# A change to a kernel

A Trainium2 kernel in Tile. Each change is traced through the code before it is run; then its result is given, and at the end why.

## The inputs

From the reference program:

~~~python
D_MODEL = 1024
BATCH = 1
SEQ = 1024
DEPTH = 1
DEC_BATCH = 1
DEC_SEQ = 64
PAST_LEN = 1024
CHUNK = 64
N_PREV_CHUNKS = 8
BAND_PAST = N_PREV_CHUNKS * CHUNK
BAND = BAND_PAST + CHUNK
HEAD_DIM = 64
H_A = 8
H_B = 8
WIDTH_A = H_A * HEAD_DIM
WIDTH_B = H_B * HEAD_DIM
MIX_WIDTH = WIDTH_A + WIDTH_B
IN_COLS = 3 * WIDTH_A + 3 * WIDTH_B + H_B
REL_CLIP = 128
Q_BLOCK = 128
N_MEM = 256
H_M = 4
HEAD_DIM_M = D_MODEL // H_M
D_FF = 2816
CONV_W = 3
EPS = 1e-6
kernel_name = "hybrid_chunk_band_fox_stream_step"
_drawn_inputs = setup_inputs
def setup_inputs(seed: int = 0) -> dict:
    key = jax.random.key(seed)
    ks = jax.random.split(key, 32)
    f32 = jnp.float32
    L = DEPTH
    la = min(BAND_PAST, PAST_LEN)
    def nrm(k, shape, scale=1.0):
        return jax.random.normal(k, shape, f32) * scale
    def gain(k, shape):
        return 1.0 + 0.1 * nrm(k, shape)
    return {
        'x_prompt': nrm(ks[0], (BATCH, SEQ, D_MODEL)),
        'x_sample': nrm(ks[1], (DEC_BATCH, DEC_SEQ, D_MODEL)),
        'cache_a_k': nrm(ks[2], (L, DEC_BATCH, la, H_A, HEAD_DIM)),
        'cache_a_v': nrm(ks[3], (L, DEC_BATCH, la, H_A, HEAD_DIM)),
        'cache_b_k': nrm(ks[4], (L, DEC_BATCH, PAST_LEN, H_B, HEAD_DIM)),
        'cache_b_v': nrm(ks[5], (L, DEC_BATCH, PAST_LEN, H_B, HEAD_DIM)),
        'cache_b_logf': jax.nn.log_sigmoid(3.0 + nrm(ks[6], (L, DEC_BATCH, PAST_LEN, H_B))),
        'cache_mem_k': nrm(ks[7], (L, DEC_BATCH, N_MEM, H_M, HEAD_DIM_M)),
        'cache_mem_v': nrm(ks[8], (L, DEC_BATCH, N_MEM, H_M, HEAD_DIM_M)),
        'state_conv': nrm(ks[9], (L, DEC_BATCH, CONV_W - 1, D_FF)),
        'mem_prompt': nrm(ks[10], (BATCH, N_MEM, D_MODEL)),
        'w_in': nrm(ks[11], (L, D_MODEL, IN_COLS), D_MODEL ** -0.5),
        'b_f': 3.0 + 0.1 * nrm(ks[12], (L, H_B)),
        'g_qa': gain(ks[13], (L, HEAD_DIM)),
        'g_ka': gain(ks[14], (L, HEAD_DIM)),
        'rel_bias': nrm(ks[15], (L, H_A, 2 * REL_CLIP + 1), 0.1),
        'g_qb': gain(ks[16], (L, HEAD_DIM)),
        'g_kb': gain(ks[17], (L, HEAD_DIM)),
        'w_o': nrm(ks[18], (L, MIX_WIDTH, D_MODEL), MIX_WIDTH ** -0.5),
        'g_norm1': gain(ks[19], (L, D_MODEL)),
        'g_norm2': gain(ks[20], (L, D_MODEL)),
        'g_mem': gain(ks[21], (L, D_MODEL)),
        'w_mq': nrm(ks[22], (L, D_MODEL, D_MODEL), D_MODEL ** -0.5),
        'w_mkv': nrm(ks[23], (L, D_MODEL, 2 * D_MODEL), D_MODEL ** -0.5),
        'g_mq': gain(ks[24], (L, HEAD_DIM_M)),
        'g_mk': gain(ks[25], (L, HEAD_DIM_M)),
        'w_mo': nrm(ks[26], (L, D_MODEL, D_MODEL), D_MODEL ** -0.5),
        'g_norm3': gain(ks[27], (L, D_MODEL)),
        'w_up': nrm(ks[28], (L, D_MODEL, 2 * D_FF), D_MODEL ** -0.5),
        'w_conv': nrm(ks[29], (L, CONV_W, D_FF), CONV_W ** -0.5),
        'b_conv': nrm(ks[30], (L, D_FF), 0.02),
        'w_down': nrm(ks[31], (L, D_FF, D_MODEL), D_FF ** -0.5),
    }
def setup_inputs(seed=0):
    import zlib
    import numpy as np
    out = dict(_drawn_inputs(seed))
    spreads = {}
    factors = {'cache_b_logf': 2.864,
     'g_qa': 7.228,
     'rel_bias': 8.0,
     'g_norm2': 4.99,
     'g_mq': 4.36,
     'b_conv': 5.477}
    for name, (base, spread) in spreads.items():
        noise = np.random.default_rng([zlib.crc32(name.encode()), seed]).standard_normal(out[name].shape)
        drawn = base * np.exp(spread * noise) if base else spread * noise
        out[name] = __import__('jax').numpy.asarray(drawn.astype(out[name].dtype))
    for name, factor in factors.items():
        out[name] = (out[name] * factor).astype(out[name].dtype)
    return out
~~~

## The kernel

This version passes the check below. Parts that the changes do not touch are left out, as marked.

~~~python
from contextlib import ExitStack
import concourse.bass as bass
import concourse.tile as tile
from concourse import mybir
from concourse._compat import with_exitstack
F32 = mybir.dt.float32
F32R = mybir.dt.float32r
ACT = mybir.ActivationFunctionType
ALU = mybir.AluOpType
AX = mybir.AxisListType
PSUM = bass.MemoryType.PSUM
DRAM = bass.MemoryType.DRAM
P = 128
T = 1024
S = 64
N = T + S
D = 1024
KT = 8
# ... lines 19 to 22 left out
SLOW = 7
LEFT = (4, 5, 6, 8)
PER = (4, 6, 7, 8, 6, 5, 6, 0, 0)
STAGE = 10
WARM = 20
EPS = 1e-6
# ... lines 29 to 32 left out
H, Q = N // 2, N // 4
ROWS = (0, 4, 1, 5, 2, 6, 3, 7)
NG = NF // 2
@with_exitstack
def hybrid_step(ctx: ExitStack, tc: tile.TileContext, i: dict, o: dict):
    nc = tc.nc
    act, dve, pool, pe = nc.scalar, nc.vector, nc.gpsimd, nc.tensor
    def f32(ap):
        return ap.bitcast(F32)
    act.preload_act_table_set("natural_log_exp_and_others")
    const = ctx.enter_context(tc.tile_pool(name="const", bufs=1, side="left"))
    dram = ctx.enter_context(tc.tile_pool(name="dram", bufs=1, space=DRAM))
# ... lines 45 to 48 left out
    gcol = const.tile([P, 4, KT], F32, name="gcol")
    mhalf = const.tile([P, 4], F32, name="mhalf")
    dve.memset(mhalf, -0.5)
    gk = const.tile([P, 2, 64], F32, name="gk")
    gd = const.tile([P, 2, 2], F32, name="gd")
    bfb = const.tile([P, 8], F32, name="bfb")
# ... lines 55 to 61 stand in the diff
        y = pl.tile([rows, n], F32, name="rsq_y", bufs=3)
        a = pl.tile([rows, n], F32, name="rsq_a", bufs=3)
        act.activation(y, ms, ACT.Ln)
        act.activation(y, y, ACT.Exp, scale=-0.5)
        dve.tensor_tensor(a, ms, y, op=ALU.mult)
        dve.scalar_tensor_tensor(a, a, -0.5, y, op0=ALU.mult, op1=ALU.mult)
        dve.scalar_tensor_tensor(out, a, 1.5, y, op0=ALU.add, op1=ALU.mult)
    small = ctx.enter_context(tc.tile_pool(name="small", bufs=1, side="left"))
    rstd1 = small.tile([P, 9], F32, name="rstd1")
    eps1 = small.tile([P, 9], F32, name="eps1")
    ssq = small.tile([P, 9], F32, name="ssq")
    flog = small.tile([P, 9, 8], F32, name="flog")
    ctok = small.tile([P, NT, 8], F32, name="ctok")
    stok = small.tile([P, 4], F32, name="stok")
# ... lines 76 to 81 stand in the diff
    wk = right.enter_context(tc.tile_pool(name="wk", bufs=1, side="right"))
    heads = ExitStack()
    wa = heads.enter_context(tc.tile_pool(name="wa", bufs=1, side="right"))
    def bank(tag):
        return ps.tile([P, 512], F32, name=tag, bufs=1 if tag in ("tq", "O") else 2)
    left = ExitStack()
    xp = left.enter_context(tc.tile_pool(name="xp", bufs=1, side="left"))
    weights = ExitStack()
    wp = weights.enter_context(tc.tile_pool(name="wp", bufs=1, side="left"))
# ... lines 91 to 93 left out
    def x_part(a, k, t0, n):
        return x2[a, t0 // 256][k // 4][:, k % 4, t0 % 256:t0 % 256 + n]
    xs = xp.tile([P, KT, 2, S], F32R, name="xs")
    def load_w(p, k):
        nw = 392 if p == 0 else 384
        raw = wp.tile([P, 392], F32, name="wraw", bufs=4)
        nc.sync.dma_start(raw[:, :nw], i["w0"][k] if p == 0 else i["w1"][p - 1, k])
        return raw
    def split_w(p, k, raw):
        nw = 392 if p == 0 else 384
        hi = wp.tile([P, 392], F32R, name="whi", bufs=12)
        lo = wp.tile([P, 392], F32R, name="wlo", bufs=12)
        act.copy(hi[:, :nw], raw[:, :nw])
# ... lines 107 to 117 stand in the diff
            xn = wk.tile([P, N], F32, name="s", bufs=4)
            nc.sync.dma_start(xn[:, :D], i["mem"][t * P:(t + 1) * P])
            act.activation(xn[:, :D], xn[:, :D], ACT.Square, scale=1.0 / 32, accum_out=msum[:, t:t + 1])
        dve.tensor_scalar(msum, msum, EPS, None, op0=ALU.add)
        rsq(wk, msum, rmem, 2)
        dve.tensor_scalar(emem, msum, EPS, None, op0=ALU.mult)
    xns = {}
    def load_stats(t):
        rows = P if t < NT else S
        xn = xns[t] = wk.tile([P, N], F32, name="s", bufs=4)
        nc.sync.dma_start(xn[:rows, :D], i["xn"][t * P:t * P + rows])
    def stats(t):
        rows = P if t < NT else S
        if t not in xns:
            load_stats(t)
        xn = xns.pop(t)
        act.activation(xn[:rows, :D], xn[:rows, :D], ACT.Square, scale=1.0 / 32, accum_out=ssq[:rows, t:t + 1])
    def stats_end(t0, t1):
        ms = wk.tile([P, 9], F32, name="ms1", bufs=2)
        n = t1 - t0
        dve.tensor_scalar(ms[:, :n], ssq[:, t0:t1], EPS, None, op0=ALU.add)
# ... lines 139 to 208 stand in the diff
        dve.tensor_reduce(m[:rows], sq[:rows].rearrange("p (h d) -> p h d", h=4), axis=AX.X, op=ALU.add)
        qk = wa.tile([P, 4, 2, 64], F32, name="qk", bufs=2)
        if kind == 0:
            pool.tensor_scalar(m[:rows], m[:rows], eps_ap, 1.0, op0=ALU.add, op1=ALU.mult)
            pool.tensor_tensor(r[:rows], m[:rows], mhalf[:rows, 0:4], op=ALU.pow)
            pool.tensor_tensor(qk[:rows], raw[:rows, :256].rearrange("p (h o d) -> p h o d", h=4, o=1).broadcast_to([rows, 4, 2, 64]),
                               r[:rows].rearrange("p (h o d) -> p h o d", o=1, d=1).broadcast_to([rows, 4, 2, 64]), op=ALU.mult)
        else:
            dve.tensor_scalar(m[:rows], m[:rows], eps_ap, None, op0=ALU.add)
            pool.tensor_tensor(r[:rows], m[:rows], mhalf[:rows, 0:4], op=ALU.pow)
            for h in range(4):
# ... lines 220 to 225 stand in the diff
        return qk, ko.rearrange("p h d -> p (h d)")
    def gained(*items, at_once=False):
        for n, (hi, lo, src, g, rows) in enumerate(items):
            if n == 0 or not at_once:
                for h, _, s, e, _ in items if at_once else items[n:n + 1]:
                    act.activation(h, s, ACT.Copy, scale=e)
            dve.scalar_tensor_tensor(lo, src[rows], g[rows], f32(hi[rows]), op0=ALU.mult, op1=ALU.subtract)
# ... lines 233 to 235 left out
    def weave(main, subs):
        j = 0
        for x, f in enumerate(main):
            f()
            while j * len(main) < len(subs) * (x + 1):
                subs[j]()
                j += 1
        for f in subs[j:]:
            f()
    def place(main, subs):
        for n, f in enumerate(main):
            f()
            for at, g in subs:
                if at == n:
                    g()
    def products(p, t):
        nw = 392 if p == 0 else 384
        pj = bank("pj")
        def one(n):
            k, (a, b) = n // 3, SPLIT[n % 3]
            pe.matmul(pj[:, :nw], x_part(a, k, t * P, P), wt[k][b][:, :nw], start=n == 0, stop=n == 3 * KT - 1)
        return pj, pieces(3 * KT, 3, one)
    def proj(p, t, pj):
# ... lines 259 to 261 left out
        raw = wa.tile([P, 256], F32, name="qkraw", bufs=2)
        act.copy(raw, pj[:, 0:256])
        sq = squares(pj[:, 0:256], P)
        vf = wa.tile([P, 2, 64], F32, name="vf", bufs=2)
        act.activation(vf.rearrange("p h d -> p (h d)"), pj[:, 256:384], ACT.Copy, scale=rstd1[:, t:t + 1])
        if p == 0:
            dve.scalar_tensor_tensor(flog[:, t], pj[:, 384:392], rstd1[:, t:t + 1], bfb, op0=ALU.mult, op1=ALU.add)
# ... lines 269 to 279 stand in the diff
            kind = p // 4
            gained((g.kh[:, :, c], g.kl[:, :, c], tq[:, 2:4], gd[:, kind, 1:2], ALL),
                   (g.q[:, :, c], g.q[64:, :, c], tq[:, 0:2], gd[:, kind, 0:1], LOWER), at_once=p == 0 and t < 4)
            vflat = vf.rearrange("p h d -> p (h d)")
            cols = slice((p % 4) * P, (p % 4) * P + P)
            if p >= 4:
                nc.sync.dma_start(o["bk"][t * P:(t + 1) * P, cols], kflat)
                nc.sync.dma_start(o["bv"][t * P:(t + 1) * P, cols], vflat)
            elif t >= 4:
                nc.sync.dma_start(o["ak"][(t - 4) * P:(t - 3) * P, cols], kflat)
                nc.sync.dma_start(o["av"][(t - 4) * P:(t - 3) * P, cols], vflat)
        return norm, turn
    def proj_sample(p, subs):
        nw = 392 if p == 0 else 384
        pj = bank("pj")
        def one(n):
            pe.matmul(pj[:, :nw], xs[:, n // 2].rearrange("p a t -> p (a t)"), wt[n // 2][n % 2][:, :nw], start=n == 0, stop=n == 2 * KT - 1)
        weave(pieces(2 * KT, 3, one), subs)
        sm = wa.tile([S, 392], F32, name="sm", bufs=1)
        act.copy(sm[:, :nw], pj[S:, :nw])
        dve.tensor_tensor(sm[:, :nw], pj[:S, :nw], sm[:, :nw], op=ALU.add)
        sq = squares(sm[:, 0:256], S)
        vf = wa.tile([P, 2, 64], F32, name="vf", bufs=2)
        act.activation(vf[:S].rearrange("p h d -> p (h d)"), sm[:, 256:384], ACT.Copy, scale=rstd1[:S, 8:9])
        if p == 0:
            dve.scalar_tensor_tensor(flog[:S, 8], sm[:, 384:392], rstd1[:S, 8:9], bfb[:S], op0=ALU.mult, op1=ALU.add)
        qk = ko = None
        def norm():
            nonlocal qk, ko
            qk, ko = qk_norm(p, sq, sm, eps1[:S, 8:9], S)
# ... lines 310 to 318 left out
    def forget():
# ... lines 320 to 338 left out
        def turned(c0):
# ... lines 340 to 342 left out
            tp = bank("tq").rearrange("p (a b) -> p a b", a=4)
# ... lines 344 to 350 left out
        def scan(n):
            nonlocal lt, cs
            cs = wk.tile([P, N], F32, name="s", bufs=4)
            if n == N:
                lt = wk.tile([P, N], F32, name="s", bufs=4)
                nc.sync.dma_start(lt[:8, 0:T], i["clogf"])
                dve.tensor_copy(lt[:8, T:N], ls)
            dve.tensor_tensor_scan(cs[:8, :n], lt[:8, :n], lt[:8, :n], 0.0, op0=ALU.add, op1=ALU.bypass)
            dve.tensor_scalar(lt[:8, :n], cs[:8, :n], -1.0, None, op0=ALU.mult)
            nc.sync.dma_start(negc if n == T else negs, lt[:8, :n])
        def back(n):
            tp = bank("tq").rearrange("p (a b) -> p a b", a=4)
            tf = tp.rearrange("p a b -> p (a b)")
            if n == T:
                for t in range(NT):
                    pe.transpose(tf[:, t * 8:t * 8 + 8], cs[:8, t * P:(t + 1) * P], ident[:8, :8])
                dve.tensor_copy(ctok.rearrange("p t h -> p (t h)"), tf[:, 0:64])
            else:
                pe.transpose(tf[:S, 0:8], cs[:8, T:N], ident[:8, :8])
                ev = tf[:S, 0:8].rearrange("p (q two) -> p q two", two=2)
# ... lines 371 to 378 stand in the diff
            if p < 4:
                t = wa.tile([P, T], F32, name="bias", bufs=2)[:, :640]
# ... lines 381 to 388 stand in the diff
                nc.sync.dma_start(t, negc[head:head + 1].broadcast_to([P, T]))
            bias[p, h] = t
    mixes = {}
    class Attn:
        def __init__(self, p, g, h):
            self.p, self.g, self.h = p, g, h
            self.lo = max(0, 2 * g - 4) if p < 4 else 0
# ... lines 396 to 398 left out
        def scores(self):
            self.s = {}
            return [lambda: self.score(0), lambda: self.score(1)]
        def score(self, j):
            p, g, h = self.p, self.g, self.h
            w0, t = self.window(j)
            n = (t - w0 + 1) * P
            s = wk.tile([P, N], F32, name="s", bufs=4)
            self.s[j] = s
            if p >= 4:
                head = 2 * (p - 4) + h
                pool.tensor_scalar(s[:, :n], bias[p, h][:, :n], ctok[:, t, head:head + 1], 1.0, op0=ALU.add, op1=ALU.mult)
                pool.affine_select(out=s[:, n - P:n], in_=s[:, n - P:n], compare_op=ALU.is_ge, fill=NEG, base=0,
                                   pattern=[[-1, P]], channel_multiplier=1)
                b = s[:, :n]
            else:
                b = bias[p, h][:, 640 - n:640]
            sp = ps.tile([P, 2, 512], F32, name="S", bufs=1).rearrange("p a b -> p (a b)")
            off = (w0 % 2) * P
            q = groups[p, g].q[:, h, j * P:(j + 1) * P]
            for kg in range(w0 // 2, t // 2 + 1):
                k0, k1 = max(w0, 2 * kg), min(t, 2 * kg + 1) + 1
                a = off + (k0 - w0) * P
                src = slice((k0 - 2 * kg) * P, (k1 - 2 * kg) * P)
                for m, kk in enumerate((groups[p, kg].kh, groups[p, kg].kl)):
                    pe.matmul(sp[:, a:a + (k1 - k0) * P], q, kk[:, h, src], start=m == 0, stop=m == 1)
            mx = wk.tile([P, 1], F32, name="mx", bufs=4)
            sm = wk.tile([P, 1], F32, name="ssum", bufs=4)
            dve.tensor_tensor_reduce(out=s[:, :n], in0=sp[:, off:off + n], in1=b, scale=-1.0, scalar=BIG,
                                     op0=ALU.add, op1=ALU.min, accum_out=mx)
            act.activation(s[:, :n], s[:, :n], ACT.Exp, bias=mx, scale=-1.0, accum_out=sm)
            dve.reciprocal(sm, sm)
            if j or p < 4:
                pool.tensor_scalar(s[:, :n], s[:, :n], sm, 1.0, op0=ALU.mult, op1=ALU.mult)
            else:
                act.activation(s[:, :n], s[:, :n], ACT.Copy, scale=sm)
        def values(self):
            (a0, a1), (b0, b1) = self.window(0), self.window(1)
            blocks = list(range(a0, b1 + 1))
            self.full = [b for b in blocks if b0 <= b <= a1]
            self.last = blocks[-1]
            self.pts = {}
            r = []
            chunks = [blocks[c:c + 4] for c in range(0, len(blocks), 4)]
            for n, ch in enumerate(chunks):
                r += [lambda ch=ch: self.turn(ch, 0), lambda ch=ch: self.turn(ch, 1)]
                if n:
                    r.append(lambda ch=chunks[n - 1]: self.sum(ch))
            return r + [lambda ch=chunks[-1]: self.sum(ch)]
        def turn(self, ch, j):
            if ch[0] not in self.pts:
                hi = wk.tile([P, 4, 2, P], F32R, name="pth", bufs=2)
                lo = wk.tile([P, 4, 2, P], F32R, name="ptl", bufs=2)
                for b in ch:
                    self.pts[b] = (hi, lo, b - ch[0])
            hi, lo, _ = self.pts[ch[0]]
            w0, w1 = self.window(j)
# ... lines 456 to 464 left out
        def sum(self, ch):
            p, g, h = self.p, self.g, self.h
            (a0, a1), (b0, b1) = self.window(0), self.window(1)
            first = ch[0] <= self.full[0] <= ch[-1]
# ... lines 469 to 471 left out
            for b in sorted(ch, key=lambda b: (b != self.full[0], b)):
                cols = slice(0 if b <= a1 else 1, 2 if b >= b0 else 1)
                hi, lo, x = self.pts[b]
# ... lines 475 to 479 left out
            if h == 0:
                mixes[p, g] = wa.tile([P, 256], F32, name="mix", bufs=2)
            mix = mixes[p, g]
            tmp = wa.tile([64, 256], F32, name="otmp", bufs=2)
            of = op.rearrange("p a b -> p (a b)")
            act.copy(tmp, of[64:])
# ... lines 486 to 488 left out
    todo, late, turns, ends, extra, held = [], [], [], [], [], []
    def substeps(slow=False):
        sc = todo[0].scores() if todo else []
        va = late.pop(0).values() if late else []
        if todo:
            late.append(todo.pop(0))
        ns, ts = [x for x, _ in turns], [x for _, x in turns]
        turns.clear()
        first = held[:]
        held[:] = ts if slow else []
        r = first[:1] + ns + first[1:] + sc[:1] + ends if slow else first + sc[:1] + ends + ns
        r += va[:1] + sc[1:] + va[1:-1] + ([] if slow else ts)
        ends[:] = va[-1:]
        return [f for f in r if f]
    def norms(*ts):
# ... lines 504 to 513 stand in the diff
        raw = raw_of["m", z] = quarter_tile(QUARTERS[z], "mraw", F32)
        nc.sync.dma_start(raw, i["memT"][4 * z:4 * z + 4].rearrange("k p t -> p k t"))
    def split_mem(k):
        z, raw = k // 4, raw_of["m", k // 4]
        if k % 4 == 0:
            mem[z] = [quarter_tile(x, f"m{x}") for x in QUARTERS]
        gained((mem[z][0][:, k % 4], mem[z][1][:, k % 4], raw[:, k % 4], gcol[:, 3, k:k + 1], ALL))
    def load_wm(n, z):
        raw = raw_of[n, z] = quarter_tile(QUARTERS[z], "mwraw", F32)
        nc.sync.dma_start(raw.rearrange("p k c -> p (k c)"), i["w_mkv"][n, z])
    def split_wm(n, y):
# ... lines 525 to 527 left out
        hi, lo = (t[:, c] for t in wm[n, z])
        raw = raw_of[n, z][:, c]
        act.copy(hi, raw)
        (dve if y % 2 else pool).tensor_tensor(lo, raw, f32(hi), op=ALU.subtract)
    def mem_piece(n, t, c):
        if c == 0:
            mpj[n, t] = bank("pj")
        for m in range(6 * c, 6 * c + 6):
            k, (a, b) = m // 3, SPLIT[m % 3]
            pe.matmul(mpj[n, t][:, :256], mem[k // 4][a][:, k % 4, t * P:(t + 1) * P], wm[n, k // 4][b][:, k % 4], start=m == 0, stop=m == 3 * KT - 1)
    beside = {2: [lambda z=z: load_mem(z) for z in range(2)], 4: [lambda z=z: load_wm(0, z) for z in range(2)],
              6: [lambda z=z: load_wm(1, z) for z in range(2)], 7: [lambda y=y: split_wm(0, y) for y in range(4)]}
# ... lines 540 to 545 stand in the diff
        nextw, rawq = [], []
# ... lines 547 to 556 stand in the diff
                subs = extra[:1] + subs[:2] + extra[1:] + subs[2:]
# ... lines 558 to 587 stand in the diff
            extra = [lambda p=np_, k=k, w=nextw, r=rawq.pop(0): w.append(split_w(p, k, r)) for k in range(6, KT)]
        if p == 0:
            forgetting = forget()
    weights.close()
    mp = left.enter_context(tc.tile_pool(name="mp", bufs=1, side="left"))
    kmd = dram.tile([4, 2, P, 256], F32, name="kmd")
    vmd = dram.tile([2, P, T], F32, name="vmd")
    gmk = mp.tile([P, 256], F32, name="gmk")
    nc.sync.dma_start(gmk, i["g_mk"].broadcast_to([P, 256]))
    kvs, stores, waiting = {}, [], []
    def flush(n):
        while len(waiting) > n:
            waiting.pop(0)()
    def mem_end(n, t):
        pj = mpj.pop((n, t))[:, :256]
        if n == 7:
            kv = wk.tile([P, 256], F32, name="sq", bufs=2)
# ... lines 605 to 609 left out
        if n < 4:
            ms = mp.tile([P, 1], F32, name="mms", bufs=2)
            r = mp.tile([P, 1], F32, name="mr", bufs=2)
            sq = wk.tile([P, 256], F32, name="sq", bufs=2)
            act.activation(sq, pj, ACT.Square, scale=1.0 / 16, accum_out=ms)
            dve.tensor_scalar(ms, ms, emem[:, t:t + 1], None, op0=ALU.add)
            rsq(mp, ms, r, 1)
            dve.scalar_tensor_tensor(kv, pj, r, gmk, op0=ALU.mult, op1=ALU.mult)
            waiting.append(lambda: nc.sync.dma_start(o["mk"][rows_, cols], kv))
        else:
# ... lines 620 to 625 left out
            else:
                waiting.append(store)
    def mem_turn(n, t):
        kv = kvs.pop((n, t))
        if n < 4:
            tq = bank("PT").rearrange("p (a b) -> p a b", a=4)
# ... lines 632 to 634 left out
            dve.tensor_copy(kt, tq[:, 0:2])
            waiting.append(lambda: nc.sync.dma_start(kmd[n].rearrange("d p t -> p d t")[:, :, t * P:(t + 1) * P], kt))
    class Sample:
        def __init__(self, p):
            self.p = p
            self.ctx = 512 if p < 4 else T
            self.nc = self.ctx // 512
            self.ck, self.cv = (i["cak"], i["cav"]) if p < 4 else (i["cbk"], i["cbv"])
        def load(self):
            p = self.p
            self.early = SAMPLES.index(p) < 4
            self.pl = mp if self.early else mq
# ... lines 647 to 654 left out
            for c in range(self.nc):
                raw = self.pl.tile([P, 4, 2, 64], F32, name="vraw", bufs=6 if self.early else 3)
                self.loaded = nc.sync.dma_start(raw.rearrange("p k h d -> p (k h d)"), self.cv[p % 4, c])
                self.v.append(raw)
        def load_bias(self):
            p, n = self.p, self.ctx + S
            b = self.s = wk.tile([P, N], F32, name="s", bufs=4)
# ... lines 662 to 668 stand in the diff
            p = self.p
            tq = bank("tq").rearrange("p (a b) -> p a b", a=4)
            heads = self.qd.rearrange("t (x h) (a d) -> t x h a d", x=2, a=2)
            for x in range(2):
                self.pair = self.pl.tile([S, 2, 64], F32, name="pair", bufs=2)
                pool.tensor_copy(self.pair, heads[:, x, :, 0])
                pe.transpose(tq[:, x, :S], self.pair.rearrange("t h d -> t (h d)"), ident[:S, :S])
            self.z = zeroed[self.early][SAMPLES.index(p) % 2]
            self.kn = self.pl.tile([P, S], F32, name="skn", bufs=2)
            for h in range(2):
                r = slice(h * S, h * S + S)
                act.activation(self.z[r, h], tq[r, 0, :S], ACT.Copy, scale=gd[r, p // 4, 0:1])
            dve.tensor_scalar(self.kn, tq[:, 1, :S], gd[:, p // 4, 1:2], None, op0=ALU.mult)
            if p >= 4:
                b = self.s
                pool.tensor_scalar(b, b, stok[:, p - 4:p - 3], 1.0, op0=ALU.add, op1=ALU.mult)
                for h in range(2):
                    r = slice(h * S, h * S + S)
                    pool.affine_select(out=b[r, T:N], in_=b[r, T:N], compare_op=ALU.is_ge, fill=NEG, base=0,
                                       pattern=[[-1, S]], channel_multiplier=1)
        def score(self):
            n, b = self.ctx, self.s
            mx = wk.tile([P, 2], F32, name="smx", bufs=2)
            sp = ps.tile([P, 2, 512], F32, name="S", bufs=1)
            sn = bank("tq").rearrange("p (a b) -> p a b", a=4)
            q = self.z.rearrange("p h t -> p (h t)")
            for c in range(self.nc):
                pe.matmul(sp[:, c], q, self.k[:, c * 512:(c + 1) * 512], start=True, stop=True)
            pe.matmul(sn[:, 0, :S], q, self.kn, start=True, stop=True)
            sf = sp.rearrange("p a b -> p (a b)")
            dve.tensor_tensor_reduce(out=b[:, :n], in0=sf[:, :n], in1=b[:, :n], scale=-1.0, scalar=BIG,
                                     op0=ALU.add, op1=ALU.min, accum_out=mx[:, 0:1])
            dve.tensor_tensor_reduce(out=b[:, n:n + S], in0=sn[:, 0, :S], in1=b[:, n:n + S], scale=-1.0, scalar=BIG,
                                     op0=ALU.add, op1=ALU.min, accum_out=mx[:, 1:2])
            n += S
            m1 = wk.tile([P, 1], F32, name="mx", bufs=4)
            sm = wk.tile([P, 1], F32, name="ssum", bufs=4)
            dve.tensor_tensor(m1, mx[:, 0:1], mx[:, 1:2], op=ALU.min)
            act.activation(b[:, :n], b[:, :n], ACT.Exp, bias=m1, scale=-1.0, accum_out=sm)
            self.r = sm
            dve.reciprocal(sm, sm)
# ... lines 710 to 726 left out
                self.op = ps.tile([P, 2, P], F32, name="O", bufs=1)[:, 0]
# ... lines 728 to 737 left out
        def out(self):
            tq = bank("PT").rearrange("p (a b) -> p a b", a=4)
# ... lines 740 to 742 left out
    units = [(n, t) for n in range(8) for t in range(2)]
# ... lines 744 to 773 left out
    ahead = [[samples[0].load], [samples[1].load], [samples[0].load_bias, samples[2].load], [samples[0].prep]]
# ... lines 775 to 785 left out
    class Stream:
# ... lines 787 to 790 left out
                raw = self.pl.tile([P, 4, P], F32, name="raw", bufs=3)
                nc.sync.dma_start(raw, srcs[self.n + len(self.raws)])
                self.raws.append(raw)
        def upto(self, n):
            while self.n < min(n, len(srcs)):
                raw = self.raws.pop(0)
                hi = self.pl.tile([P, 4, P], F32R, name="hi", bufs=4)
                lo = self.pl.tile([P, 4, P], F32R, name="lo", bufs=4)
# ... lines 799 to 827 left out
    first = [Product(2 * m, mixr, c, c == 2, apart=c == 0) for m, c in ((0, 0), (0, 1))]
    def parts(pl, name):
        return [[pl.tile([P, N + 4], F32R, name=f"{name}{x}{k}")[:, :N] for k in range(KT)] for x in range(2)]
    def open_left():
        nonlocal stream
        left.close()
        stream = Stream(late_left.enter_context(tc.tile_pool(name="wr", bufs=1, side="left")))
        x = late_left.enter_context(tc.tile_pool(name="x0", bufs=1, side="left")).tile([P, 384], F32, name="x0")
        ha = mixes.enter_context(tc.tile_pool(name="ha", bufs=1, side="left"))
# ... lines 837 to 846 left out
        def split_mix(n):
            k, c = place_of(n)
            hi, lo = (mixr[z][k][:, c] for z in range(2))
# ... lines 850 to 865 left out
    for x in range(len(samples) + 1):
        if not line and ha is None:
            ha, split, early_x = open_left()
# ... lines 869 to 880 left out
        subs = new[:1] + old[:2] + new[1:] + old[2:-1] + fin[:1] + old[-1:] + fin[1:]
        main = line[:PER[x]]
        del line[:PER[x]]
        if ha and x == left_at:
            pieces = first[0].pieces
            subs = new[:1] + old[:2] + split[0][:1] + new[1:] + split[0][1:2]
            subs += [lambda: stream.upto(1)] + old[2:-1] + split[0][2:4] + [lambda: stream.upto(2)]
            subs += [pieces[0], split[0][4], pieces[1], split[0][5]] + old[-1:] + [pieces[2], split[0][6], pieces[3], split[0][7]]
        elif ha:
            main = pieces[4:] + [f for two in zip(split[1], first[1].pieces) for f in two]
            subs = [lambda: stream.upto(4)] + subs
# ... lines 892 to 907 left out
    pl = ctx.enter_context(tc.tile_pool(name="pl", bufs=1, side="right"))
# ... lines 909 to 925 left out
    def project(j, x, order, firsts, res, out, nxt, gi, accs, after):
        acc = [row(tag) for tag in accs]
        for n, (m, c) in enumerate(order):
# ... lines 929 to 943 left out
            hi, lo = (nxt[z][m][:, c0:c0 + cn] for z in range(2))
# ... lines 945 to 948 left out
            else:
                sq = row("qlo", cn)
# ... lines 951 to 958 left out
    def after_o(c, acc):
        c0, cn = CHUNKS[c]
        st = bank("PT").rearrange("p (t z) -> p t z", z=2)
# ... lines 962 to 988 left out
        raw = kvraw.pop((h, what))
# ... lines 990 to 992 left out
    class Mem:
# ... lines 994 to 1015 left out
        def norm(self):
            st = bank("PT").rearrange("p (t z) -> p t z", z=2)
            ms = pl.tile([P, 3], F32, name="ms", bufs=2)
# ... lines 1019 to 1028 left out
        def score(self, t):
            if t == 0:
                self.sp = ps.tile([P, 2, 512], F32, name="S", bufs=1)
                self.s, self.sps = {}, {}
            sp = self.sp[:, t, :256] if t < 2 else bank("O")[:, :256]
            rows = self.rows[t]
            k = kv[self.h, "k" + (self.parts[-1][2] if t == 2 else "P")]
            n = 0
            for d in range(2):
                for a, b in SPLIT:
                    pe.matmul(sp[:rows], self.q[a][:, d, t * P:t * P + rows], k[b][:, d], start=n == 0, stop=n == 5)
                    n += 1
            self.sps[t] = sp
            self.mx = getattr(self, "mx", None) or {}
            mx = self.mx[t] = pl.tile([P, 1], F32, name="mx", bufs=4)
            dve.tensor_reduce(mx[:rows], sp[:rows], axis=AX.X, op=ALU.max)
# ... lines 1045 to 1064 left out
        def value(self, d):
# ... lines 1066 to 1073 left out
            for z in range(2):
                a, b = max(self.c0, z * H), min(self.c0 + self.cn, z * H + H)
                if a < b:
                    hi, lo = (oT[z][x][2 * self.h + d][:, a - z * H:b - z * H] for x in range(2))
# ... lines 1078 to 1093 left out
    for n, u in enumerate(mems):
        h, c = u.h, u.c
        a, b = (mems[n - 1] if n else None), (mems[n - 2] if n > 1 else None)
        subs = attending(a, b) + take()
# ... lines 1098 to 1125 left out
    def evict_mo(m, z, q0, q1, src, x):
# ... lines 1127 to 1133 left out
        else:
            sq = long_row("qlo")[:, :q1 - q0]
            act.activation(sq, x, ACT.Square, scale=1.0 / 32)
            (dve if z and m == ROWS[-1] else pool).tensor_tensor(accs[z][:, q0:q1], accs[z][:, q0:q1], sq, op=ALU.add)
    def two_parts(hi, lo, t, e=None):
        act.copy(hi, t)
        (e or dve).tensor_tensor(lo, t, f32(hi), op=ALU.subtract)
    def gained_parts(m, hi, lo, x):
        act.activation(hi, x, ACT.Copy, scale=g3[m])
        dve.scalar_tensor_tensor(lo, x, g3[m], f32(hi), op0=ALU.mult, op1=ALU.subtract)
# ... lines 1144 to 1146 left out
    for w, m in enumerate(ROWS):
        x = long_row("qhi")
        nc.sync.dma_start(x, x1d[m, :, 0:H])
        for q in range(2):
            n = 2 * w + q
            g = Product(32 + 2 * w, oT[0], (q * Q, Q), q == 1)
            subs = [(at - 8 * n, f) for at, f in last if 0 <= at - 8 * n < 8] + take()
# ... lines 1154 to 1158 left out
    for _, f in take():
# ... lines 1160 to 1177 left out
        dve.tensor_scalar(halves(a), both(w), EPS, None, op0=ALU.add)
        act.activation(y, a, ACT.Ln)
        act.activation(y, y, ACT.Exp, scale=-0.5)
# ... lines 1181 to 1187 left out
        return stream.pl.tile([P, 4, P], F32 if tag == "raw" else F32R, name=tag, bufs=3 if tag == "raw" else 4).rearrange("p k c -> p (k c)")
# ... lines 1189 to 1206 left out
    def prepare(g):
# ... lines 1208 to 1220 left out
        hi, lo = ops[n, what] = parts_.take()
# ... lines 1222 to 1285 left out
    def t4_parts():
        tsum["M4"] = []
        for j in range(4):
            lo = row_part("pth") if j == 0 else half_row(3 + j)
# ... lines 1290 to 1300 left out
    def add(out, w, t, op=ALU.add):
        dve.tensor_tensor(halves(out), both(w), halves(t), op=op)
    class Gate:
# ... lines 1304 to 1323 left out
        def conv(self, r):
            f, gp, t = self.f[r], gps[r], ts[r]
            for z in range(2):
                if r == 0 or z:
                    for a, b, s in SEGMENTS[z]:
                        dst = gp[:, z * H + a + s:z * H + b + s]
# ... lines 1330 to 1337 left out
            for z in range(2):
                for a, b, s in SEGMENTS[z]:
                    dst = t[:, z * H + a + s - 2:z * H + b + s - 2]
# ... lines 1341 to 1343 left out
    def value(gate, r, z, w, t):
        g = ts[r]
        for a, b, s in SEGMENTS[z]:
            dst = g[:, z * H + a + s - 2:z * H + b + s - 2]
# ... lines 1348 to 1432 left out
        S = sums[f]
# ... lines 1434 to 1446 left out
        S = sums[f]
# ... lines 1448 to 1459 left out
    def finish_down(what, m, w):
        k, z = {"M2": (m, 0), "M1": (m, 0), "M5": (m + 4, 1), "M3": (m, 1), "M6": (m, 1), "M7": (m + 4, 1), "M4": (m + 4, 0)}[what]
        dst = y_of(k, z)
# ... lines 1463 to 1496 left out
    opening = {"M2", "M1", "M5", "M6"}
    closing = {"M2", "M1", "M3", "M4"}
    for s, (what, f) in enumerate(steps):
# ... lines 1500 to 1515 left out
        for m in range(4):
            two = [(x, z) for x in ((s,) if f < NG - 2 else (s, s + 1)) for z in range(2)]
            for x, z in sorted(two, key=lambda v: v[1]) if m == 3 and what == "M4" else two:
                la, ra = down_ops[x]
                first, final = steps[x][1] == 0, steps[x][1] == NG - 1
# ... lines 1521 to 1535 left out
        for _ in range(len(later[what]) and 1):
# ... lines 1537 to 1626 left out
~~~

## The check

Each version is built for the chip and then run in the instruction-level simulator with its race detector on. The run must end, and the outputs must be finite and agree with the reference within bounds. A version can fail by a data race, a semaphore race, a deadlock, NaN or inf, wrong values, a read of memory that it has not written, or a refusal by the build. The simulator fills memory that was never written with NaN and refuses most reads of bytes that still belong to an earlier tile. Tile gives a tile its slot at its first write; tiles of one tag take their slots in the order in which the code first writes them, while other ready work may be reordered; a deadlock over slots is found when the kernel is built.

## Change 1, to the kernel above

~~~diff
--- before.py
+++ after.py
@@ -55,7 +55,7 @@
     mixd = dram.tile([8, P, T], F32, name="mixd")
     sqk = dram.tile([8, S, 512], F32, name="sqk")
     sv = dram.tile([8, S, P], F32, name="sv")
-    rows = dram.tile([8, P, 769], F32, name="rows")
+    rows = dram.tile([8, S, 769], F32, name="rows")
     negc = dram.tile([8, T], F32, name="negc")
     negs = dram.tile([8, N], F32, name="negs")
     def rsq(pl, ms, out, n, rows=P):
@@ -76,6 +76,8 @@
     msum, rmem, emem = (small.tile([P, 2], F32, name=x) for x in ("msum", "rmem", "emem"))
     dve.memset(flog, 0.0)
     dve.memset(ssq, 1.0)
+    two = small.tile([P, 2], F32, name="two")
+    dve.memset(two, 1.0)
     right = ExitStack()
     banks = ExitStack()
     ps = banks.enter_context(tc.tile_pool(name="ps", bufs=1, space=PSUM))
@@ -107,11 +109,8 @@
         e = dve if k % 2 and (p == 0 or k > 3) else pool
         e.tensor_tensor(lo[:, :nw], raw[:, :nw], f32(hi[:, :nw]), op=ALU.subtract)
         return hi, lo
-    def split_x(hi, lo, raw, k, first):
-        if k % 2 and first:
-            pool.tensor_scalar(hi, raw, gcol[:, 0, k:k + 1], 1.0, op0=ALU.mult, op1=ALU.mult)
-        else:
-            act.activation(hi, raw, ACT.Copy, scale=gcol[:, 0, k:k + 1])
+    def split_x(hi, lo, raw, k):
+        act.activation(hi, raw, ACT.Copy, scale=gcol[:, 0, k:k + 1])
         dve.scalar_tensor_tensor(lo, raw, gcol[:, 0, k:k + 1], f32(hi), op0=ALU.mult, op1=ALU.subtract)
     def mem_stats():
         for t in range(2):
@@ -139,70 +138,107 @@
         rsq(wk, ms[:, :n], rstd1[:, t0:t1], n)
         dve.tensor_scalar(eps1[:, t0:t1], ms[:, :n], EPS, None, op0=ALU.mult)
     def load_x(c, z):
-        n = 256 if c < 4 else S
-        if c in (1, 2):
+        if c < 4:
             raw = f32(wk.tile([P, 4, 2, P], F32R, name=("pth", "ptl")[z], bufs=2)).rearrange("p k a t -> p k (a t)")
+            nc.sync.dma_start(raw, i["xT"][4 * z:4 * z + 4, :, c * 256:c * 256 + 256].rearrange("k p t -> p k t"))
         else:
-            raw = wk.tile([P, N], F32, name="s", bufs=4)[:, :4 * n].rearrange("p (k t) -> p k t", k=4)
-        nc.sync.dma_start(raw, i["xT"][4 * z:4 * z + 4, :, c * 256:c * 256 + n].rearrange("k p t -> p k t"))
+            raw = wk.tile([P, N], F32, name="s", bufs=4)[:, :KT * S].rearrange("p (k t) -> p k t", k=KT)
+            nc.sync.dma_start(raw, i["xT"][:, :, T:N].rearrange("k p t -> p k t"))
         return raw
     def split_col(c, k, raw):
-        if c < 4 and k % 4 == 0:
+        if k % 4 == 0:
             for a, part in enumerate(("hi", "lo")):
                 x2.setdefault((a, c), []).append(quarter_tile(part, f"x{part}"))
-        dst = [xs[:, k, a] for a in range(2)] if c == 4 else [x_part(a, k, c * 256, 256) for a in range(2)]
-        split_x(*dst, raw[:, k % 4], k, c == 0)
-    def columns(c, z, raw=None):
-        raw = raw or load_x(c, z)
-        return [lambda k=k: split_col(c, k, raw) for k in range(4 * z, 4 * z + 4)]
+        split_x(*[x_part(a, k, c * 256, 256) for a in range(2)], raw, k)
+    def columns(c, z, raw):
+        return [lambda k=k: split_col(c, k, raw[:, k % 4]) for k in range(4 * z, 4 * z + 4)]
+    def sample_columns(raw):
+        def gain():
+            pool.tensor_tensor(raw, raw, gcol[:, 0].rearrange("p (k o) -> p k o", o=1).broadcast_to([P, KT, S]), op=ALU.mult)
+        def split():
+            act.copy(xs[:, :, 0], raw)
+            dve.tensor_tensor(xs[:, :, 1], raw, f32(xs[:, :, 0]), op=ALU.subtract)
+        return [gain, split]
     def load_rows(p):
         for head in range(2 * p, 2 * p + 2):
-            nc.sync.dma_start(rows[head], i["table"][head:head + 1].broadcast_to([P, 769]))
+            nc.sync.dma_start(rows[head], i["table"][head:head + 1].broadcast_to([S, 769]))
     warm = bank("tq")
     for _ in range(WARM):
         pe.transpose(warm[:, :P], ident, ident)
-    wraws, xraws = [load_w(0, 0)], [wk.tile([P, N], F32, name="s", bufs=4)[:, :1024].rearrange("p (k t) -> p k t", k=4) for _ in range(2)]
-    def load_x0(a, b):
-        nc.sync.dma_start(xraws[a // 4][:, a % 4:a % 4 + b - a], i["xT"][a:b, :, 0:256].rearrange("k p t -> p k t"))
-    load_x0(0, 2)
-    nc.sync.dma_start(gcol, i["gcol"].rearrange("n p k -> p n k"))
-    wraws.append(load_w(0, 1))
-    load_x0(2, 4)
-    wraws += [load_w(0, k) for k in (2, 3)]
-    load_x0(4, 8)
-    for k in (4, 6):
-        raw = wa.tile([P, T], F32, name="bias", bufs=2)[:, :784].rearrange("p (k c) -> p k c", k=2)
-        nc.sync.dma_start(raw, i["w0"][k:k + 2].rearrange("k p c -> p k c"))
-        wraws += [raw[:, 0], raw[:, 1]]
-    for t in range(2):
-        load_stats(t)
-    xraws += [load_x(1, z) for z in range(2)]
-    wt = []
+    quads = [wk.tile([P, N], F32, name="s", bufs=4)[:, :1024].rearrange("p (k t) -> p k t", k=2) for _ in range(4)]
+    wraws = []
     for k in range(KT):
-        wt.append(split_w(0, k, wraws[k]))
-        split_col(0, k, xraws[k // 4])
+        if k < 4:
+            wraws.append(load_w(0, k))
+        else:
+            if k % 2 == 0:
+                raw = wa.tile([P, T], F32, name="bias", bufs=2)[:, :784].rearrange("p (k c) -> p k c", k=2)
+            nc.sync.dma_start(raw[:, k % 2], i["w0"][k])
+            wraws.append(raw[:, k % 2])
+        nc.sync.dma_start(quads[k // 2][:, k % 2], i["xT"][k, :, 0:512])
+        if k == 0:
+            nc.sync.dma_start(gcol, i["gcol"].rearrange("n p k -> p n k"))
     nc.sync.dma_start(bfb, i["b_f"].broadcast_to([P, 8]))
     for d in range(2):
         nc.sync.dma_start(gd[d * 64:(d + 1) * 64], i["gqkT"])
     for kind in range(2):
         nc.sync.dma_start(gk[:, kind], i["gqk"][kind, 1:2].broadcast_to([P, 64]))
-    xraws += [load_x(2, z) for z in range(2)]
-    for t in (2, 3):
-        load_stats(t)
+    xraws = {2: [load_x(2, z) for z in range(2)]}
     load_rows(0)
     ramp = [len(nc.cur_bb.bb.instructions)]
+    quad = [bank(tag) for tag in ("tq", "O", "PT", "PT")]
+    wt = []
+    def square(k):
+        raw, total = quads[k // 2][:, k % 2], quads[0][:, 0]
+        if k % 2:
+            dve.scalar_tensor_tensor(raw, raw, 1.0 / 1024, raw, op0=ALU.mult, op1=ALU.mult)
+        else:
+            act.activation(raw, raw, ACT.Square, scale=1.0 / 32)
+        if k:
+            pool.tensor_tensor(total, total, raw, op=ALU.add)
+    def quad_mm(k, t, a, b):
+        pe.matmul(quad[t][:, :392], x_part(a, k, t * P, P), wt[k][b][:, :392], start=k == 0 and a + b == 0, stop=k == KT - 1 and b == 1)
+    def stats4():
+        st = bank("pj")[:, :8].rearrange("p (t z) -> p t z", z=2)
+        for t in range(4):
+            pe.matmul(st[:, t], quads[0][:, 0, t * P:t * P + P], two, start=True, stop=True)
+        ms = wk.tile([P, 9], F32, name="ms1", bufs=2)
+        dve.tensor_scalar(ms[:, :4], st[:, :, 0], EPS, None, op0=ALU.add)
+        rsq(wk, ms[:, :4], rstd1[:, 0:4], 4)
+        dve.tensor_scalar(eps1[:, 0:4], ms[:, :4], EPS, None, op0=ALU.mult)
+    TERMS = ((0, 0), (1, 0), (0, 1))
+    for k in range(KT):
+        wt.append(split_w(0, k, wraws[k]))
+        for c in range(2):
+            split_col(c, k, quads[k // 2][:, k % 2, c * 256:c * 256 + 256])
+        if k:
+            square(k - 1)
+        if k == KT - 1:
+            square(k)
+        else:
+            for a, b in TERMS:
+                for t in range(4):
+                    quad_mm(k, t, a, b)
+    for z in range(2):
+        for f in columns(2, z, xraws[2][z]):
+            f()
+    for t in range(4):
+        for a, b in TERMS:
+            quad_mm(KT - 1, t, a, b)
+        if t == 1:
+            stats4()
     class Group:
         def __init__(self):
             self.kh = wa.tile([P, 2, 256], F32R, name="kh", bufs=5)
             self.kl = wa.tile([P, 2, 256], F32R, name="kl", bufs=5)
             self.v = wa.tile([P, 2, 2, 2, 64], F32R, name="v", bufs=5)
-            self.q = wa.tile([P, 2, 256], F32R, name="q", bufs=2)
+            self.q = None
     groups = {}
     def squares(src, rows):
         sq = wk.tile([P, 256], F32, name="sq", bufs=2)
         act.activation(sq[:rows], src, ACT.Square, scale=0.125)
         return sq
-    def qk_norm(p, sq, raw, eps_ap, rows):
+    def qk_norm(p, sq, raw, eps_ap, rows, stored=True):
         kind = p // 4
         m = wa.tile([P, 4], F32, name="m", bufs=3)
         r = wa.tile([P, 4], F32, name="r", bufs=3)
@@ -220,6 +256,8 @@
                 pool.tensor_scalar(qk[:rows, h],
                                    raw[:rows, h * 64:(h + 1) * 64].rearrange("p (o d) -> p o d", o=1).broadcast_to([rows, 2, 64]),
                                    r[:rows, h:h + 1], 1.0, op0=ALU.mult, op1=ALU.mult)
+        if not stored:
+            return qk, None
         ko = wa.tile([P, 2, 64], F32, name="ko", bufs=2)
         pool.tensor_tensor(ko[:rows], qk[:rows, 2:4].rearrange("p h a d -> p (h a d)")[:, 64:192].rearrange("p (h d) -> p h d", h=2),
                            gk[:rows, kind:kind + 1].broadcast_to([rows, 2, 64]), op=ALU.mult)
@@ -269,11 +307,13 @@
         qk = kflat = None
         def norm():
             nonlocal qk, kflat
-            qk, kflat = qk_norm(p, sq, raw, eps1[:, t:t + 1], P)
+            qk, kflat = qk_norm(p, sq, raw, eps1[:, t:t + 1], P, p >= 4 or t >= 4)
             dve.tensor_copy(g.v[:, j, :, 0], vf)
             dve.tensor_tensor(g.v[:, j, :, 1], vf, f32(g.v[:, j, :, 0]), op=ALU.subtract)
         def turn():
             tq = bank("tq").rearrange("p (a b) -> p a b", a=4)
+            if g.q is None:
+                g.q = wa.tile([P, 2, 256], F32R, name="q", bufs=2)
             for h in range(4):
                 pe.transpose(tq[:, h], qk[:, h].rearrange("p a d -> p (a d)"), ident)
             c = slice(j * P, j * P + P)
@@ -371,8 +411,8 @@
                 dve.tensor_copy(stok[0:S], ev[:, :, 0])
                 act.copy(stok[S:P], ev[:, :, 1])
         return [[logs]] + [[lambda a=a: turned(a)] for a in (0, 4, 8)] + [[lambda: scan(T)], [lambda: back(T), lambda: scan(N)], [lambda: back(N)]]
-    def toeplitz(head, q, n, c=0):
-        return bass.AP(rows.tensor, rows.offset + head * P * 769 + 128 + 769 * c, [[768, q], [1, n]])
+    def toeplitz(head, n):
+        return bass.AP(rows.tensor, rows.offset + head * S * 769 + 128, [[768, S], [1, n]])
     bias = {}
     def load_bias(p):
         for h in range(2):
@@ -381,8 +421,8 @@
                 head = 2 * p + h
                 dve.memset(t[0:64, 576:640], NEG)
                 dve.memset(t[64:128, 0:64], NEG)
-                nc.sync.dma_start(t[0:64, 0:576], toeplitz(head, 64, 576))
-                nc.sync.dma_start(t[64:128, 64:640], toeplitz(head, 64, 576, 64))
+                nc.sync.dma_start(t[0:64, 0:576], toeplitz(head, 576))
+                nc.sync.dma_start(t[64:128, 64:640], toeplitz(head, 576))
             else:
                 t = wa.tile([P, T], F32, name="bias", bufs=2)
                 head = 2 * (p - 4) + h
@@ -504,10 +544,6 @@
         return [lambda t=t: stats(t) for t in ts] + [lambda: stats_end(ts[0], ts[-1] + 1)]
     def scale_gain():
         dve.tensor_scalar(gd[:, :, 0], gd[:, :, 0], 0.125, None, op0=ALU.mult)
-    early = {1: lambda: (norms(0, 1) + columns(1, 0, xraws[2]), []),
-             2: lambda: (columns(1, 1, xraws[3]), [scale_gain] + norms(2, 3) + columns(2, 0, xraws[4]) + [lambda: load_bias(0)]),
-             3: lambda: (columns(2, 1, xraws[5]), norms(4, 5)), 4: lambda: ([], columns(3, 0)), 5: lambda: ([], columns(3, 1) + norms(6)),
-             6: lambda: ([], norms(7, 8) + columns(4, 0) + columns(4, 1))}
     mem, wm, mpj, raw_of = {}, {}, {}, {}
     QUARTERS = ("hi", "lo")
     def load_mem(z):
@@ -540,6 +576,38 @@
     for z in range(2):
         beside.setdefault(4 + z, []).extend(lambda k=k: split_mem(k) for k in range(4 * z, 4 * z + 4))
     forgetting = []
+    units = [Attn(0, g, h) for g in range(4) for h in range(2)]
+    mains, norm_of, turn_of = {}, {}, {}
+    def evict(t):
+        pj = quad[t] if t < 4 else mains[t]
+        norm_of[t], turn_of[t] = proj(0, t, pj)
+    def E(t):
+        return [lambda: evict(t)]
+    def Z(t):
+        return [lambda: norm_of[t]()]
+    def R(t):
+        return [lambda: turn_of[t]()]
+    def U(n, j):
+        return [lambda: units[n].score(j)]
+    def V(n):
+        units[n].s = {}
+        return units[n].values()
+    xraw3 = [None, None]
+    def load_x3(z):
+        xraw3[z] = load_x(3, z)
+    def split_x3(z):
+        return [lambda k=k: split_col(3, k, xraw3[z][:, k % 4]) for k in range(4 * z, 4 * z + 4)]
+    xsraw = []
+    def split_xs():
+        return [lambda n=n: sample_columns(xsraw[0])[n]() for n in range(2)]
+    opening = {
+        4: E(0) + [scale_gain, lambda: load_bias(0)] + E(1) + Z(0) + [lambda: load_x3(0), lambda: load_x3(1)] + E(2) + Z(1) + E(3)
+           + [lambda: load_stats(4), lambda: load_stats(5)] + R(0),
+        5: Z(2) + U(0, 0) + R(1) + norms(4, 5) + Z(3) + U(0, 1) + split_x3(0) + E(4) + U(1, 0),
+        6: split_x3(1) + R(2) + U(1, 1) + V(0) + [lambda: load_stats(6)] + Z(4) + R(3) + U(2, 0) + E(5) + norms(6),
+        7: V(1) + [lambda: load_stats(7), lambda: xsraw.append(load_x(4, 0))] + U(2, 1) + Z(5) + R(4) + norms(7) + U(3, 0) + E(6) + split_xs(),
+        8: V(2) + U(3, 1) + Z(6) + R(5) + U(4, 0) + E(7) + V(3) + U(4, 1) + norms(8) + R(6)}
+    units[4].s = {}
     for p, np_ in zip(PAIRS, PAIRS[1:] + (None,)):
         if p:
             wt = nextw
@@ -547,10 +615,14 @@
         if p:
             load_bias(p)
         for t in range(NT):
-            subs = substeps(p == 0 and t < SLOW) if p or t != 1 else []
-            if p == 0 and t in early:
-                ahead, behind = early[t]()
-                subs = subs[:t == 3] + ahead + subs[t == 3:] + behind
+            if p == 0 and t < 4:
+                continue
+            if p == 0:
+                subs = opening[t]
+            else:
+                subs = substeps()
+                if (p, t) == (1, 1):
+                    subs += substeps()
             if np_ is None:
                 subs += beside.get(t, [])
             if t == 0:
@@ -558,30 +630,32 @@
                 extra = []
             elif forgetting:
                 subs += forgetting.pop(0)
-            if t % 2 == 0 and t:
+            if p and t % 2 == 0 and t:
                 todo += [Attn(p, t // 2 - 1, h) for h in range(2)]
-            if p == 0 and t < 2:
-                opened = products(p, t) if t == 0 else opened
-                if t:
-                    pj, main = products(p, t)
-                    weave([f for two in zip(opened[1], main) for f in two], subs)
-                    turns += [proj(p, 0, opened[0]), proj(p, 1, pj)]
+            pj, main = products(p, t)
+            weave(main, subs)
+            if p:
+                turns.append(proj(p, t, pj))
             else:
-                pj, main = products(p, t)
-                weave(main, subs)
-                turns.append(proj(p, t, pj))
+                mains[t] = pj
             if t == 3 and p < 3:
                 load_rows(p + 1)
             if p == 0 and t == 5:
                 ramp.append(len(nc.cur_bb.bb.instructions))
-            if np_:
-                if t > 3:
-                    nextw.append(split_w(np_, t - 4, rawq.pop(0)))
-                rawq.append(load_w(np_, t))
+            for k in (2 * t - 8, 2 * t - 7) if p == 0 else (t,) if np_ else ():
+                if (t > 5 if p == 0 else t > 3):
+                    nextw.append(split_w(np_, k - 4, rawq.pop(0)))
+                rawq.append(load_w(np_, k))
             if p == PAIRS[3] and t == 4:
                 mem_stats()
-        subs = substeps()
-        todo += [Attn(p, 3, h) for h in range(2)]
+        if p:
+            subs = substeps()
+            todo += [Attn(p, 3, h) for h in range(2)]
+        else:
+            subs = opening[8]
+            todo += units[5:]
+            late.append(units[4])
+            turns.append((lambda: norm_of[7](), lambda: turn_of[7]()))
         turns.append(proj_sample(p, subs))
         if np_:
             nextw += [split_w(np_, k, rawq.pop(0)) for k in range(4, 6)]
@@ -662,7 +736,7 @@
             for h in range(2):
                 r = slice(h * S, h * S + S)
                 if p < 4:
-                    nc.sync.dma_start(b[r, :n], toeplitz(2 * p + h, S, n))
+                    nc.sync.dma_start(b[r, :n], toeplitz(2 * p + h, n))
                 else:
                     nc.sync.dma_start(b[r, :n], negs[2 * (p - 4) + h:2 * (p - 4) + h + 1].broadcast_to([S, n]))
         def prep(self):
~~~

### Trace

1. The diff, in order.
 - `rows` shrinks to `[8, S, 769]`, and `load_rows` and `toeplitz` lose their 64-row shift.
 - A new SBUF tile `two` is set to 1.0.
 - `split_x` drops its pool branch.
 - `load_x`, `split_col`, `columns` and `sample_columns` change. `load_x` takes tags `pth`/`ptl` for c<4 and `s` for the sample.
 - Start-up loads `quads` (all four `s` slots), `wraws` and two `bias` slots. The first four token tiles accumulate in banks `tq`, `O`, `PT`, `PT`. `stats4` uses a `pj` bank.
 - `Group.q` is allocated in `turn`, and `qk_norm` gains `stored`.
 - `early` is replaced by `opening`, with `units`, `E`, `Z`, `R`, `U`, `V`.
 - The main loop skips t<4 for p=0, the weight prefetch is doubled for p=0, and there are two `substeps()` at (1,1).

2. Does the smaller `rows` stay in bounds with the same values? The address is `head * S * 769 + 128 + 768*q + x`, which is row q, column 128-q+x. The largest is 128 + 768*63 + 575 = 49087, below 64*769 = 49216. Columns run from 65 to 703, so no row wraps. The old second half (row 64+q, column 128-q+x) read equal values, since all rows of a head are copies. Geometry closes.

3. Start-up sums. `square(k)` gives x²/1024 in place, on ACT for even k and DVE for odd k. `pool` adds each into `quads[0][:, 0]`, which k=0 wrote first. `square(k - 1)` follows the `split_col` calls that read the same raw data. `stats4` then multiplies 128 columns by `two`, written by `dve.memset(two, 1.0)`. Each of its four matmuls is a lone start-and-stop group on its own columns. The Trainium skill's PSUM page says `first_mm` clears bits and not data, so packing them in one bank holds.

4. Quad accumulation. `start=k == 0 and a + b == 0` is true for the first of `TERMS`, and `stop` for (0,1) at k=7. Four groups sit in four separate banks: `tq` 1, `O` 1, `PT` 2. With `pj` 2 and `S` 2 that is eight. `evict(0..3)` frees `tq` before `R(0)`, `O` and `PT` before `V(0)`. Closed.

5. Slots of `vf`, `qkraw`, `sq` (two each). E0, E1, Z0, E2, Z1, E3 alternate. Z2 and Z3 come before E4 and E5. E6 needs vf4, which R4's store releases earlier in `opening[7]`; E7 needs R5, earlier in `opening[8]`. For `qk` (two), R(n) always precedes Z(n+2). Norm 7 in p=1 follows R5. Closed.

6. `q` (two slots). R4 needs group 0's scores, which end with U(1,1) in `opening[6]`. R6 needs U(3,1), placed before it. At p=1, t=1 the turn needs units 4 and 5 scored: U(4,1), then t=0. At t=3 it needs units 6 and 7, both in the doubled t=1. Closed.

7. `s` (four). After `quads`, opening 5 holds st4, st5, s00, s01 and then s10, with st4 and st5 freed by `norms(4, 5)` before U(0,1). `opening[7]` peaks at s20, the sample columns, s21, s30, once `norms(7)` has freed its tile. Four fit. `norms(n)` precedes `E(n)` throughout, so `rstd1` is written first.

8. Weight prefetch for p=0: t=4 loads k=0,1; t=5 loads 2,3; t=6 splits 0 and 1 and loads 4,5; t=7 splits 2 and 3 and loads 6,7. Splits 4 and 5 follow, and `extra` has 6 and 7. With four `wraw` slots this holds.

9. What goes with the skipped trips? The loop begins with `if p == 0 and t < 4:` and then `continue`. Everything below it is lost for t=0..3 of p=0. `products`, `weave` and `proj` are replaced by the quad code. The prefetch is replaced by the two-k tuple. `todo` is replaced by `units`. One more statement stands there: `if t == 3 and p < 3:` with `load_rows(p + 1)`. For p=0 it ran at t=3 and wrote heads 2 and 3. Who does it now?

10. The printed calls of `load_rows` are `load_rows(0)` at start-up, writing `rows[0]`, `rows[1]`, and the one at t==3. At p=0, t=3 never arrives there, and t=4..7 fail `t == 3`. `opening` holds `load_bias(0)` but no `load_rows(1)`. For p=1 the call is `load_rows(2)` (heads 4, 5), for p=2 `load_rows(3)` (heads 6, 7). So heads 2 and 3 of `rows` are written by nobody in the printed code. `PAIRS` itself is in an omitted line, but the (1, 1) case and `p < 4` bias handling show that pair 1 is processed.

11. The reader: at p=1, `load_bias(1)` runs for heads 2 and 3 and issues `nc.sync.dma_start(t[0:64, 0:576], toeplitz(head, 576))` and the second half. Both read bytes at head*S*769 that no DMA has filled. `rows` is a DRAM tile with writes to heads 0 and 1 alone, and no earlier tile is shown there; the bytes of heads 2 and 3 carry the fill, NaN. `Sample(1).load_bias` reads the same heads.

12. Propagation. In `score`, `b = bias[p, h][:, 640 - n:640]` goes into `dve.tensor_tensor_reduce`, whose output is `s`. `Exp` keeps a NaN, `accum_out=sm` sums it, and the normalised row is NaN. It then passes through `values` into `mix` and the outputs. No select overwrites those columns; the two memsets cover only the 64-column corners.

13. Weighing. Slots, banks, bounds and the start-up arithmetic closed. The one fault is certain on every schedule: heads 2 and 3 of the bias table are never filled. The cause is an unwritten read. Since the memory is filled rather than refused, the expected symptom is NaN in pair 1's bias and scores; a report as an unwritten read is the nearest alternative.

Verdict before the run: it produces NaN or inf (chance of passing: 4 in 100).

### Result

The version produced NaN or inf.

~~~text
NonfiniteError: rows_75 has 36864 nan elements, 100%
~~~

## Trying a fix

Step 10 found it: `load_rows(1)` is lost behind `continue`. In the message, `rows_75` is the tile `rows`, and 36864 is 64*576, one `toeplitz(head, 576)` read, NaN throughout. Pair 0 must again load heads 2 and 3 in a trip that still runs.

~~~diff
--- before.py
+++ after.py
@@ -639,5 +639,5 @@
             else:
                 mains[t] = pj
-            if t == 3 and p < 3:
+            if t == (3 if p else 4) and p < 3:
                 load_rows(p + 1)
             if p == 0 and t == 5:
~~~

Trip t=4 of pair 0 now calls `load_rows(1)`, before `load_bias(1)` and `Sample(1)` read heads 2 and 3; pairs 1 and 2 keep t=3. The two copies go from DRAM to DRAM and take no SBUF slot, so space and slot counts stay. The remaining risk is a race or wrong value in the new opening that the early stop hid; the traced sums and slot orders make that less likely. Chance of passing: 85 in 100.

The patched version passed the check.

The run confirms that the missing load was the only fault the check finds; the patched version was not run on a chip. The patch cures it by restoring the two copies one trip later than before the change, and gives up no part of the change. "Pair 0 must again load heads 2 and 3 in a trip that still runs" is too narrow: a call beside `load_rows(0)` would also supply them. That pair 1 follows rests on the left-out `PAIRS`.

## Why change 1 failed

A DRAM tile holds the kernel's data only where something has written it, so in this kernel every head of `rows` has to be written by some `load_rows` call, each of which writes two heads, before `toeplitz` reads it. Before the change, pair 0 reached t=3 and the same test supplied the next pair's heads. A chip would be harmed too: by the code nothing writes those DRAM bytes, so pair 1's bias would be whatever they held (not run).

The trace in hindsight. Steps 9 and 10 decided it, by asking what the `continue` takes with it and listing the printed `load_rows` calls.

Step 13 is wrong about the place of the symptom, though not about the verdict: "the expected symptom is NaN in pair 1's bias and scores". The message names the DRAM source of the read instead, so step 12's path through the scores to the outputs was not needed. Step 1 has a small slip: only `toeplitz` had a 64-row shift (its argument `c`); `load_rows` just goes from `P` broadcast rows to `S`. It also lists `sample_columns`, which is new, among what changes.

With `PAIRS` omitted, step 10 inferred from the printed `(p, t) == (1, 1)` case and the `p < 4` bias handling that pair 1 is processed; the result confirms that heads left unwritten are read. The bounds in step 2 (49087 below 49216) recount correctly. The slot and bank closings in steps 4 to 8 fit the patched version, which keeps that code and passed.

To carry over. When a change makes a loop skip trips with `continue`, list every statement below it, whether or not it tests the loop index, and find who now does its work for the skipped values, or why that work is no longer needed; here a prefetch tied to `t == 3` vanished for p=0 only.
